# A change to a kernel

A Trainium2 kernel in Tile. Each change is traced through the code before it is run; then its result is given, and at the end why.

## The inputs

From the reference program:

~~~python
D_MODEL = 1024
BATCH = 1
SEQ = 512
DEPTH = 1
GRID_W = 64
CTX_LEN = 256
N_MIXERS = 2
MIXER_DELTA = 0
MIXER_HYENA = 1
N_DELTA_LAYERS = (DEPTH - MIXER_DELTA + N_MIXERS - 1) // N_MIXERS
N_HYENA_LAYERS = (DEPTH - MIXER_HYENA + N_MIXERS - 1) // N_MIXERS
EPS = 1e-6
DN_HEAD_DIM = 128
DN_HEADS = D_MODEL // DN_HEAD_DIM
DN_INNER = DN_HEADS * DN_HEAD_DIM
DN_CONV = 5
DN_CHUNK = 64
DN_CHUNK_LOG2 = 6
DN_PROJ = 4 * DN_INNER + 4 * DN_HEADS
HY_WIDTH = D_MODEL
HY_SHORT = 3
HY_BANDS = 16
HY_EMB = 1 + 2 * HY_BANDS
HY_FF = 64
HY_FAST = 0.3
HY_SLOW = 1.5
HY_TARGET = 1e-2
PEER_HEADS = 8
PEER_NKEYS = 128
PEER_EXPERTS = PEER_NKEYS * PEER_NKEYS
PEER_DK = 256
PEER_TOPK = 16
PEER_BLOCK = 128
kernel_name = "hybrid_deltanet_hyena_peer_dit"
~~~

The reference program's inputs, by name, type and shape:

~~~text
x: float32 [1, 512, 1024]
c: float32 [1, 1024]
ctx: float32 [1, 256, 1024]
c_ctx: float32 [1024]
ada_w: float32 [1, 1024, 6144]
ada_b: float32 [1, 6144]
norm_g: float32 [1, 2, 1024]
dn_w_in: float32 [1, 1024, 4128]
dn_conv_w: float32 [1, 5, 3072]
dn_a_log: float32 [1, 2, 8]
dn_dt_bias: float32 [1, 2, 8]
dn_norm_g: float32 [1, 128]
dn_w_out: float32 [1, 1024, 1024]
hy_w_in: float32 [0, 1024, 3072]
hy_conv_w: float32 [0, 3, 3072]
hy_conv_b: float32 [0, 3072]
hy_f_w1: float32 [0, 33, 64]
hy_f_b1: float32 [0, 64]
hy_f_w2: float32 [0, 64, 64]
hy_f_b2: float32 [0, 64]
hy_f_w3: float32 [0, 64, 64]
hy_f_b3: float32 [0, 64]
hy_f_w4: float32 [0, 64, 4096]
hy_freq: float32 [0, 64]
hy_skip: float32 [0, 2, 1024]
hy_w_out: float32 [0, 1024, 1024]
peer_w_q: float32 [1, 1024, 2048]
peer_keys: float32 [1, 8, 2, 128, 128]
peer_u: float32 [1, 16384, 1024]
peer_v: float32 [1, 16384, 1024]
final_g: float32 [1024]
~~~

## The kernel

This version passes the check below. Parts that the changes do not touch are left out, as marked.

~~~python
from contextlib import ExitStack
import numpy as np
import concourse.bass as bass
import concourse.tile as tile
from concourse import mybir
from concourse._compat import with_exitstack
F32 = mybir.dt.float32
F32R = mybir.dt.float32r
F16 = mybir.dt.float16
I32 = mybir.dt.int32
U32 = mybir.dt.uint32
AF = mybir.ActivationFunctionType
OP = mybir.AluOpType
AX = mybir.AxisListType
PSUM = bass.MemoryType.PSUM
DRAM = bass.MemoryType.DRAM
P = 128
D = 1024
NC = D // P
TL = 512
TC = 256
H = 8
EPS = 1e-6
NEG = -30000.0
NKEY = 128
TOPK = 16
NBLK = 128
SEG = ((0, 1, 16), (1, 1, 8), (2, 2, 5), (4, 4, 3), (8, 8, 1))
NCAND = sum(n * w for _, n, w in SEG)
GSC = 2.0 ** 15
# ... lines 31 to 38 stand in the diff
FIN = 100
LAST = 3
VA = 2
RATE = (0.85, 2.8)
WB = (2, 3)
NG = 2
NS2 = 6
# ... lines 46 to 53 stand in the diff
HOLD = 4
MK = (6, 2)
LQ = 5
LH = 10
ER = False
PI = (0, 0)
PS = (0, 0)
CONSTS = ("ident", "le", "ge", "ones", "iota", "half")
CONSTS_R = ("gt", "lt", "ident", "negf", "negb")
def const_array():
# ... lines 64 to 66 left out
    parts = {
        "ident": (m == i).astype(f),
# ... lines 69 to 72 left out
        "ones": np.ones((P, P), f),
        "negf": np.where(i >= m, 0.0, NEG).astype(f),
        "negb": np.where(i <= m, 0.0, NEG).astype(f),
        "iota": np.broadcast_to(i, (P, P)).astype(f),
        "half": np.where(m % 32 < 16, 1.0 - i % 2, i % 2).astype(f)[:, :2],
    }
    return [np.ascontiguousarray(np.concatenate([parts[k] for k in ks], axis=1)) for ks in (CONSTS, CONSTS_R)]
# ... lines 80 to 87 stand in the diff
        raw = self.tp.tile([P, len(CONSTS_R), P], F32, name="raw", tag="big", bufs=1)
        nc.scalar.dma_start(raw, a["constr"].rearrange("p (n i) -> p n i", i=P))
        cr = cst.tile([P, len(CONSTS_R), P], F32R, name="cr")
        nc.vector.tensor_copy(cr, raw)
        self.strict_r, self.ident_r, self.neg_r = cr[:, 0:2], cr[:, 2, :], cr[:, 3:5]
        self.incl = (C["le"], C["ge"])
        self.strict = tuple(cr[:, i, :].bitcast(F32) for i in range(2))
        self.cw = cst.tile([P, 24, 5], F32, name="cw")
        nc.scalar.dma_start(self.cw, a["convw"])
        self.dnng = cst.tile([P, 1], F32, name="dnng")
        nc.scalar.dma_start(self.dnng, a["dnng"])
        al = cst.tile([P, 16], F32, name="al")
        nc.scalar.dma_start(al, a["alog"].partition_broadcast(P))
        self.dtb = cst.tile([P, 16], F32, name="dtb")
        nc.scalar.dma_start(self.dtb, a["dtb"].partition_broadcast(P))
        self.wba = cst.tile([P, NC, 32], F32, name="wba")
        nc.scalar.dma_start(self.wba, a["wba"])
        self.nega = al
    def tmp(self, name, tag, bufs, shape=(P, 512), dt=F32):
        return self.tp.tile(list(shape), dt, name=name, tag=tag, bufs=bufs)
    def sh(self, name, shape=(P, 512)):
        return self.tmp(name, "sh", self.nsh, shape)
    def junk(self):
# ... lines 111 to 118 stand in the diff
        return self.psum("pw", 2)
    def mods_rows(self, i, w, rows):
        nc = self.nc
        mp = self.pk()
        for k in range(NC):
            nc.tensor.matmul(mp[0:2, :], self.c2[:, k, :], w[:, k, :], start=k == 0, stop=k == NC - 1)
        nc.scalar.copy(rows[:, i], mp[0:2, :])
    def mods_turn(self, rows):
        mt = self.pw()
        for q in range(4):
            for m in range(2):
                o = (q * 2 + m) * 2
                self.nc.tensor.matmul(mt[:, o:o + 2], rows[:, m, q * P:(q + 1) * P], self.C["ident"][0:2, 0:2], start=q + m == 0,
                                      stop=True, skip_group_check=True)
        self.mods_end(slice(0, 4), slice(0, 2), mt[:, 0:16].rearrange("p (c m s) -> p c m s", m=2, s=2))
    def mods_dots(self, w, cb2, s_, junk):
# ... lines 135 to 138 left out
        self.mods_end(slice(4, 8), slice(s_, s_ + 1), self.ma[:, 4:8, :, s_:s_ + 1])
    def mods_end(self, cs, ss, src):
        nc, ma, ns = self.nc, self.ma, ss.stop - ss.start
        nc.vector.tensor_tensor(ma[:, cs, :, ss], src, self.adab[:, 0:2, cs].rearrange("p m c -> p c m")[:, :, :, None].to_broadcast([P, 4, 2, ns]),
                                op=OP.add)
        nc.vector.scalar_tensor_tensor(ma[:, cs, 1, ss], ma[:, cs, 1, ss], 1.0, self.ng[:, 0, cs, None].to_broadcast([P, 4, ns]),
                                       op0=OP.add, op1=OP.mult)
    def mods_rest(self, cb, i):
        nc, mod = self.nc, self.mod
# ... lines 148 to 155 left out
    def norm_sq(self, src, T, c):
        sq = self.tmp("sq", "hn", NB["hn"])
# ... lines 158 to 160 left out
        self.nc.tensor.matmul(st[:, :T], self.C["ones"], sq[:, :T], start=c == 0, stop=c == NC - 1)
    def norm_rs(self, st, T):
        nc = self.nc
        rs = self.sp.tile([P, TL], F32, name="rs")
# ... lines 165 to 180 left out
    def decays(self, ba_ps, nt, nm, res):
        nc, sp, C = self.nc, self.sp, self.C
        def small(name, dt=F32, cols=16):
            return self.tp.tile([P, nt, cols], dt, name=f"{name}_", bufs=1)
        f = lambda n, s: sp.tile(s, F32, name=f"{n}_{nm}")
        res.update(nt=nt, ssk=f("ssk", [P, nt, 8]), br2=f("br2", [P, 2, nt, 8]), br2k=f("br2k", [P, 2, nt, 8]), nrm=f("nrm", [P, nt, 8]))
# ... lines 187 to 225 left out
        for dr in range(2):
            gd = small(f"gd{dr}", cols=8)
            nc.vector.tensor_copy(gd, g[:, :, dr * 8:dr * 8 + 8])
            for q, lt in enumerate((self.incl[dr], self.strict[dr], C["ones"])):
                o = (q * 2 + dr) * n8
                nc.tensor.matmul(gp[:, o:o + n8], lt, gd.rearrange("p t h -> p (t h)"), start=first, stop=True,
                                 skip_group_check=True)
# ... lines 233 to 241 left out
    def w_load(self, src):
        w = self.wp.tile([P, NC, P], F32, name="w", tag="w", bufs=WB[0])
        self.nc.sync.dma_start(w, src)
        return w
    def w_split(self, w, to=None):
        nc = self.nc
        wh, wl = to or [self.wp.tile([P, NC, P], F32R, name=n, tag=n, bufs=WB[1]) for n in ("wh", "wl")]
        nc.scalar.copy(wh, w)
        nc.gpsimd.tensor_tensor(wl, w, wh.bitcast(F32), op=OP.subtract)
        return wh, wl
    def products(self, z, src, w, T):
        wh, wl = w
# ... lines 254 to 257 left out
    def project(self, src, w, T):
        z = self.pz()
        for _ in self.products(z, src, w, T):
            pass
        return z
    def conv(self, z, T, rows, ch, acc=None):
        nc, cw = self.nc, self.cw
        if acc is None:
            acc = self.tmp("acc", "acc", NB["acc"])
# ... lines 267 to 276 left out
    def to_tokens(self, src, nt):
        tr = self.pw()
        for t in range(nt):
            self.nc.tensor.transpose(tr[:, t * P:(t + 1) * P], src[:, t * P:(t + 1) * P], self.C["ident"])
# ... lines 281 to 289 left out
    def decay_rows(self, h, drs, g, tag="sh"):
        nc, nt = self.nc, g["nt"]
        rs = []
# ... lines 293 to 302 left out
    def decay_sums(self, rs, drs, g):
        nc, nt = self.nc, g["nt"]
        dp = self.pk() if nt == 2 else self.psum("aux", 1)
        w = nt * P
        for i, dr in enumerate(drs):
            o = dp[:, i * w:(i + 1) * w]
            nc.tensor.matmul(o, self.ident_r, self.neg_r[:, dr:dr + 1, :].to_broadcast([P, nt, P]), start=i == 0, stop=False,
                             skip_group_check=True)
            for n, r in enumerate(rs):
                nc.tensor.matmul(o, self.strict_of(r, dr),
                                 r[:, i * nt:(i + 1) * nt].rearrange("p t i -> p (t i)"), start=False, stop=n == len(rs) - 1,
                                 skip_group_check=True)
# ... lines 315 to 320 left out
        nc, nt = self.nc, g["nt"]
# ... lines 322 to 328 left out
    def inv_work(self, N, nf, pool):
        ws = pool.tile([P, 4096], F32, name="inv", tag="big", bufs=1)
        A, V = (ws[:, i * 1024:(i + 1) * 1024].rearrange("p (a b) -> p a b", b=32) for i in range(2))
        UT = ws[:, 2048:4096].rearrange("p (k x) -> p k x", x=64)
        Cc = ws[:, 2048:3072].rearrange("p (x k) -> p x k", k=32)
        return N, nf, A, V, UT, Cc, self.tp.tile([P, 256], F32, name="invT", bufs=2)
# ... lines 335 to 364 left out
    def inv_merge(self, N, nf, A, V, UT, Cc, T_):
        nc = self.nc
        W = A
# ... lines 368 to 435 left out
    def scan_unit(self, dr, t, g4, kT, kn, vn, U, inst, g, first=False, last=False, lat=None):
# ... lines 437 to 451 left out
        pp = self.pk()
# ... lines 453 to 464 left out
        if lat is not None:
            qp = self.pz()
            for h in hs:
                mm(qp, h, qT[:, h, tok], S[:, dr, h, :])
            for h in hs:
                if first_o:
                    nc.scalar.activation(o[:, t, h, :], qp[:, cl(h)], AF.Copy, scale=g["eG"][:, dr, t, h:h + 1])
                else:
                    nc.vector.scalar_tensor_tensor(o[:, t, h, :], qp[:, cl(h)], g["eG"][:, dr, t, h:h + 1], o[:, t, h, :],
                                                   op0=OP.mult, op1=OP.add)
        if not last:
            s_ps = self.pw() if lat is not None else self.psum("aux", 1)
            for h in hs:
                mm(s_ps, h, kn[:, t, h, :], v2[:, h % 4, :])
            for h in hs:
                if first:
                    nc.scalar.copy(S[:, dr, h, :], s_ps[:, cl(h)])
                else:
                    nc.vector.scalar_tensor_tensor(S[:, dr, h, :], S[:, dr, h, :], g["gl"][:, dr, t, h:h + 1], s_ps[:, cl(h)],
                                                   op0=OP.mult, op1=OP.add)
        yield
        if lat is not None:
            ap_ = self.pz()
            for h in hs:
                mm(ap_, h, qa[:, h, :], v1[:, h % 4, :])
            os_ = o[:, t, 4 * g4:4 * g4 + 4, :]
            nc.vector.tensor_tensor(os_, ap_.rearrange("p (h v) -> p h v", v=P), os_, op=OP.add)
            yield
    def run(self):
        nc, a, C, mod, ng, dram, tc = self.nc, self.a, self.C, self.mod, self.ng, self.dram, self.tc
# ... lines 495 to 504 stand in the diff
            kn_d = dram.tile([P, 4, H, P], F32, name="kn_d")
            qa_d = dram.tile([2, 4, P, H, P], F32, name="qa_d")
            gate_d = dram.tile([P, H, TL], F32, name="gate_d")
            ssq = sp.tile([P, 4, 8], F32, name="ssq")
            self.ma = sp.tile([P, NC, 2, 2], F32, name="ma")
            self.modh = sp.tile([P, 8, NC], F32, name="modh")
            self.nsh = NSH
            b1, r1, r2 = ExitStack(), ExitStack(), ExitStack()
            ub = pool(r1, "ub", 1, side="right")
            self.tp = pool(b1, "tb", 1)
            self.c2 = sp.tile([P, NC, 2], F32, name="c2")
            nc.sync.dma_start(self.c2, a["c2"])
            adaT = [unit("adaT", [P, 4, D]) for _ in range(2)]
            xT = unit("xT", [P, NC, TL])
            xcb = unit("xcb", [P, 4, D])
            xc = xcb[:, 0:2].rearrange("p a (c t) -> p (a c) t", t=TC)
            cb = sp.tile([P, D], F32, name="cb")
# ... lines 522 to 538 left out
            st_ = self.pw()
# ... lines 540 to 553 left out
            ws, st, stores, gc, gl = {}, [dict() for _ in jobs], [], {}, {}
# ... lines 555 to 557 left out
            def load(n):
                if n < nj:
                    kind, h = jobs[n]
                    ws[n] = self.w_load(a["w_in"][col[kind] + h])
                elif n < nj + NO:
                    ws[n] = self.w_load(a["w_out"][n - nj])
            def split(n):
                if n < nj + NO:
                    ws[n] = self.w_split(ws[n])
            def Pj(n):
                kind, h = jobs[n]
                g, T, rows, nt = geo(kind)
                st[n]["z"] = self.project(hc if kind[0] == "c" else hl, ws.pop(n), T)
            def taps(n):
                kind, h = jobs[n]
                g, T, rows, nt = geo(kind)
                if kind != "g":
                    st[n]["acc"] = self.conv(st[n]["z"], T, rows, col[kind] + h, kTc[:, h, :] if kind == "ck" else None)
            def silu(n):
                kind, h = jobs[n]
                g, T, rows, nt = geo(kind)
# ... lines 579 to 588 left out
            def grams(n):
                kind, h = jobs[n]
                g, T, rows, nt = geo(kind)
# ... lines 592 to 598 left out
            def B(n):
                kind, h = jobs[n]
                if kind == "q":
                    tr = st[n]["tr"] = self.pw()
                    for t in range(4):
                        nc.tensor.matmul(tr[:, t:t + 1], st[n]["sq"][:, t * P:(t + 1) * P], C["ones"][:, 0:1], start=t == 0, stop=True,
                                         skip_group_check=True)
# ... lines 606 to 609 left out
            def copies(n):
                kind, h = jobs[n]
                g, T, rows, nt = geo(kind)
                if kind == "g":
                    return
                tr = st[n]["tr"]
                if kind[-1] == "v":
                    if h == 0:
                        nc.scalar.activation(g["nrm"], g["ssk"], AF.Sqrt)
                    for t in range(nt):
                        nc.scalar.activation((vc if kind == "cv" else vn)[:, t, h, :], tr[:, t * P:(t + 1) * P], AF.Copy,
                                             scale=g["nrm"][:, t, h:h + 1])
# ... lines 622 to 630 left out
            def mats(n):
                kind, h = jobs[n]
                g, T, rows, nt = geo(kind)
# ... lines 634 to 651 left out
            rows = knc.rearrange("p t h d -> p (t h d)")[0:2, :].rearrange("p (i x) -> p i x", x=512)
# ... lines 653 to 655 left out
            pr = []
# ... lines 657 to 681 left out
            wp = [[self.tmp("w3", "st", NB["st"], (P, 4, P), F32R) for _ in range(2)] for _ in range(2)]
# ... lines 683 to 692 left out
            dec = self.decays(bac, 2, "c", gc)
# ... lines 694 to 706 left out
            units = [(dr, i, g4) for i in range(2) for dr in range(2) for g4 in range(2)]
# ... lines 708 to 735 left out
            for t in range(1, nj + 3):
# ... lines 737 to 804 left out
                if t == LH + 4:
                    self.norm_lo(hn.pop(7), TL, hl[0], hl[1], bal, 7)
                    N[0], N[1] = unit("Nf", [P, 32, P]), unit("Nb", [P, 32, P])
                    dec = self.decays(bal, 4, "l", gl)
                    next(dec)
                if t == LH + 5:
                    for _ in dec:
# ... lines 812 to 821 left out
                for t0, n, i0 in MODS:
# ... lines 823 to 825 left out
                if t >= 3:
                    load(t + 3)
            r3.close()
            b1.close()
            b3, b4 = ExitStack(), ExitStack()
            self.tp = pool(b3, "tb3", 1)
            uc = pool(b4, "uc", 1)
            self.nsh = NS2
            kT = unit("kT", [P, H, TL])
            o = unit("o", [P, 4, H, P])
            qT = uc.tile([P, H, TL], F32, name="qT")
# ... lines 837 to 843 stand in the diff
                    nc.sync.dma_start(kT[:, :, t * P:(t + 1) * P], k_d[:, :, t * P:(t + 1) * P])
                for t in t2:
                    nc.sync.dma_start(kn[:, t], kn_d[:, t])
                for t in t2:
                    nc.sync.dma_start(qT[:, :, t * P:(t + 1) * P], q_d[:, :, t * P:(t + 1) * P])
                load_qa(0, t2[0])
                load_qa(1, t2[1])
            sm = lambda n: sp.tile([P, 4, 8], F32, name=n)
            rq2, sso, sc, rq = sm("rq2"), sm("sso"), sm("sc"), sm("rq")
            nc.vector.tensor_scalar(ssq, ssq, EPS, float(P), op0=OP.add, op1=OP.mult)
            nc.vector.reciprocal(rq2, ssq)
            nc.scalar.activation(rq, rq2, AF.Sqrt)
            halves = (slice(1, 3), slice(0, 4, 3))
            def out_norm(r):
                for n, t in enumerate(range(4)[r]):
                    for h in range(H):
# ... lines 860 to 862 left out
                        else:
                            nc.scalar.activation(self.junk(), o[:, t, h, :], AF.Square, accum_out=sso[:, t, h:h + 1])
                nc.vector.tensor_tensor(sc[:, r], sso[:, r], rq2[:, r], op=OP.mult)
                nc.scalar.activation(sc[:, r], sc[:, r], AF.Sqrt, scale=1.0 / P, bias=self.eps_t)
                nc.vector.reciprocal(sc[:, r], sc[:, r])
                nc.vector.tensor_tensor(sc[:, r], sc[:, r], rq[:, r], op=OP.mult)
                for t in range(4)[r]:
                    nc.vector.tensor_tensor(o[:, t], o[:, t], sc[:, t, :, None].to_broadcast([P, H, P]), op=OP.mult)
            def gated(r, yv):
                gts = self.tmp("gt", "gt", 1, (P, H, 2, P))
                for n, t in enumerate(range(4)[r]):
                    nc.sync.dma_start(gts[:, :, n, :], gate_d[:, :, t * P:(t + 1) * P])
                for h in range(0, H, 2):
                    gt, y = gts[:, h:h + 2], self.sh("y")
                    tr = self.pw()
                    for i in range(2):
                        for n, t in enumerate(range(4)[r]):
                            nc.tensor.transpose(tr[:, (2 * i + n) * P:(2 * i + n + 1) * P], o[:, t, h + i, :], C["ident"])
                    nc.vector.scalar_tensor_tensor(y, tr, self.dnng, gt.rearrange("p h t i -> p (h t i)"), op0=OP.mult, op1=OP.mult)
                    hi, lo = (yv[:, i, h:h + 2, :].rearrange("p h t -> p (h t)") for i in range(2))
                    nc.scalar.copy(hi, y)
                    (nc.gpsimd if h % 4 else nc.vector).tensor_tensor(lo, y, hi.bitcast(F32), op=OP.subtract)
            yv = []
            for n in range(4):
                live = []
                for dr in range(2):
# ... lines 889 to 891 left out
                    for g4 in range(2):
                        live.append(self.scan_unit(dr, t, g4, kT, kn, vn, N[dr], t * 8, gl, last=n == 3,
                                                   lat=(qT, qas[dr, t], o, n < 2)))
                while live:
                    live = [u for u in live if next(u, 0) is None]
            for r in halves:
                if r is halves[1]:
                    b4.close()
                    r2.close()
                    b4, r4 = ExitStack(), ExitStack()
                    tb4, hp = pool(b4, "tb4", 1), pool(r4, "hp", 1, side="right")
                    wo = {n: ws.pop(nj + n) for n in range(NO)}
                    for n_ in range(NO, NC):
                        wo[n_] = self.w_split(self.w_load(a["w_out"][n_]),
                                              [tb4.tile([P, NC, P], F32R, name=k, bufs=NC - NO) for k in ("wH", "wL")])
                out_norm(r)
# ... lines 908 to 933 stand in the diff
    dbg = dbg or {}
    def dump(name, src):
        if name in dbg:
            nc.sync.dma_start(dbg[name], src)
    cst = ctx.enter_context(tc.tile_pool(reuse_waits="tile", name="cst", bufs=1))
    dram = ctx.enter_context(tc.tile_pool(reuse_waits="tile", name="dram", bufs=1, space=DRAM))
    cbuf = cst.tile([P, (len(CONSTS) - 1) * P + 2], F32, name="cbuf")
    nc.sync.dma_start(cbuf, a["consts"])
    C = {k: cbuf[:, n * P:min((n + 1) * P, 5 * P + 2)] for n, k in enumerate(CONSTS)}
    eps_t = cst.tile([P, 1], F32, name="eps_t")
    nc.vector.memset(eps_t, EPS)
    adab = cst.tile([P, 6, NC], F32, name="adab")
    nc.scalar.dma_start(adab, a["adab"])
    ng = cst.tile([P, 2, NC], F32, name="ng")
# ... lines 948 to 978 stand in the diff
    def project(self, out, w, sl, cs=range(NC)):
        for c in cs:
            for n, (i, x_) in enumerate(((0, self.xH), (0, self.xL), (1, self.xH))):
                self.nc.tensor.matmul(out, w[i][:, c, :], x_[:, c, sl], start=c == 0 and n == 0, stop=c == NC - 1 and n == 2)
                yield
    def u_load(self, b):
        if b < NBLK and b not in self.U:
            self.U[b] = self.load(self.a["uT"][b], [P, NC, P])
    def u_split(self, b, eng):
        if b < NBLK:
            self.U[b] = self.split(self.U[b], eng)
    def u_gelu(self, b):
        z = self.Z.pop(b)
        if b < NKEEP:
            ge = self.keep[:, b, :]
        else:
            ge = self.t2("ge")[:, :TD]
        self.nc.scalar.activation(ge, z, AF.Gelu)
        if NKEEP <= b < NPRE:
            self.nc.scalar.dma_start(self.pre_d[:, b - NKEEP, :], ge)
        return ge
    def u_pre(self):
        for b in range(NPRE):
            self.u_load(b + 3)
            self.u_split(b + 1, self.nc.gpsimd)
            self.Z[b] = self.ph()[:, :TD]
            for i, _ in enumerate(self.project(self.Z[b], self.U.pop(b), slice(TGA, TL))):
                if i == 8 and b:
                    self.u_gelu(b - 1)
                yield
        self.u_gelu(NPRE - 1)
    def pump(self, n):
        for _ in range(n):
            next(self.gen, None)
    def gather(self, k):
        nc, a = self.nc, self.a
        r = self.rows.tile([P, D], F32, name="row")
        nc.gpsimd.indirect_dma_start(out=r, out_offset=None, in_=a["u"] if k < P else a["v"],
                                     in_offset=bass.IndirectOffsetOnAxis(ap=self.idx[:, k % P:k % P + 1], axis=0))
        self.R[k] = r
    def consume(self, k):
        nc = self.nc
        r = self.R.pop(k)
        if k < P:
            nc.vector.scalar_tensor_tensor(r, r, 1.0, self.xg, op0=OP.mult, op1=OP.mult, accum_out=self.hid_g[:, k:k + 1])
            return
        k -= P
        if k == 0:
            nc.scalar.activation(self.coef, self.hid_g, AF.Gelu)
            nc.vector.tensor_tensor(self.coef, self.coef, self.gate_g, op=OP.mult)
            nc.vector.tensor_scalar(self.yg, r, self.coef[:, 0:1], None, op0=OP.mult)
        else:
            nc.vector.scalar_tensor_tensor(self.yg, r, self.coef[:, k:k + 1], self.yg, op0=OP.mult, op1=OP.add)
    def rows_step(self):
        if self.ng_ < 2 * P:
            self.gather(self.ng_)
        if self.ng_ >= 3:
            if self.ng_ - 3 < 2 * P:
                self.consume(self.ng_ - 3)
        self.ng_ += 1
    def run(self):
# ... lines 1040 to 1053 stand in the diff
            wg = w1.enter_context(tc.tile_pool(reuse_waits="tile", name="wg", bufs=1))
            psw = w1.enter_context(tc.tile_pool(reuse_waits="tile", name="psw", bufs=6, space=PSUM))
            py = lambda: psw.tile([P, 512], F32, name="py", tag="y")
            sel = wg.tile([P, 3, nt * P], F32, name="sel")
            with ExitStack() as w2:
# ... lines 1059 to 1110 stand in the diff
            wk = wt.tile([P, P], F32, name="wk")
            nc.vector.max(v[:, 0:8], src)
            nc.vector.match_replace(wk[:, :n], v[:, 0:8], src, -3.0e38)
            nc.vector.max(v[:, 8:16], wk[:, :n])
            nc.vector.max_index(ix[:, 0:8], v[:, 0:8], src)
            nc.vector.max_index(ix[:, 8:16], v[:, 8:16], wk[:, :n])
        def choose(n, sc):
            for t in range(nt):
                top16(sc[:, t * P:(t + 1) * P], P, val[:, t, n, :], idu[:, t, n, :])
            if n % 2 == 0:
                return
            cd = t2("cd", (P, nt, NCAND))
            off = 0
            for i0, ni, w in SEG:
                dst = cd[:, :, off:off + ni * w].rearrange("p t (i j) -> p t i j", j=w)
                nc.vector.tensor_tensor(dst, val[:, :, n - 1, i0:i0 + ni, None].to_broadcast([P, nt, ni, w]),
                                        val[:, :, n:n + 1, 0:w].to_broadcast([P, nt, ni, w]), op=OP.add)
                off += ni * w
            for t in range(nt):
                top16(cd[:, t, :], NCAND, tv[:, t, n // 2, :], pos[:, t, n // 2, :])
        Q, SC = {}, {}
        def scores(n):
            s_ps = py()
            for t in range(nt):
                nc.tensor.matmul(s_ps[:, t * P:(t + 1) * P], Q[n][:, t * P:(t + 1) * P], ky[:, n, :], start=t == 0, stop=True,
# ... lines 1136 to 1155 stand in the diff
            for _ in self.project(z, W.pop(n), slice(0, TL)):
                pass
            scores(n - 1)
# ... lines 1159 to 1164 stand in the diff
        self.pump(PUMP[0])
        choose(15, SC.pop(15))
        R = nt * H
        dec = wq.tile([P, 5, R * TOPK], F32, name="dec", tag="dec")
        gate_ = sel[:, 2]
# ... lines 1170 to 1176 stand in the diff
        nc.vector.tensor_tensor(gate3, f3(tv), f3(tv)[:, :, 0:1].to_broadcast([P, R, TOPK]), op=OP.subtract)
        nc.scalar.activation(gate_, gate_, AF.Exp)
        nc.vector.tensor_copy(v3(pf), f3(pos))
        nc.vector.tensor_scalar(ii, pf, -45.0, 0.0, op0=OP.add, op1=OP.max)
        for s in (16, 24, 29, 34, 37, 40, 43):
            nc.vector.scalar_tensor_tensor(ii, pf, float(s), ii, op0=OP.is_ge, op1=OP.add)
        self.pump(PUMP[1])
        ident16 = wq.tile([P, P], F16, name="ident16")
        nc.vector.tensor_copy(ident16, C["ident"])
        s_ps = (py(), py())
        pend = []
        def flush():
            for p_, k, t_ in pend:
                nc.tensor.matmul(s_ps[p_], ident16, t_, start=k == 0, stop=k == TOPK - 1)
            pend.clear()
        for p_, pick in ((0, ii), (1, jj)):
            if p_:
                nc.vector.tensor_tensor(jj, pf, ii, op=OP.subtract)
                for f, m in ((2.0, 16.0), (2.0, 8.0), (3.0, 6.0), (8.0, 8.0)):
                    nc.vector.tensor_scalar(t0, ii, f, m, op0=OP.mult, op1=OP.min)
                    nc.vector.tensor_tensor(jj, jj, t0, op=OP.subtract)
            tab = idf.rearrange("p t (h q) k -> p (t h) q k", q=2)[:, :, p_, :]
            for k in range(TOPK):
                t_ = wt.tile([P, R * TOPK], F16, name="pick", bufs=8)
                nc.vector.scalar_tensor_tensor(v3(t_), v3(pick), float(k), tab[:, :, k:k + 1].to_broadcast([P, R, TOPK]),
                                               op0=OP.is_equal, op1=OP.mult)
                pend.append((p_, k, t_))
# ... lines 1204 to 1214 left out
    def gates_phase(self, wg, es, py, sel):
        nc, C = self.nc, self.C
        nt = TL // P
        wt = es.enter_context(self.tc.tile_pool(reuse_waits="tile", name="wt3", bufs=2))
# ... lines 1219 to 1222 left out
        for t in range(1, nt):
            tr = py()
            for q in range(3):
                nc.tensor.transpose(tr[:, q * P:(q + 1) * P], sel[:, q, t * P:(t + 1) * P], C["ident"])
# ... lines 1227 to 1233 left out
        nb = TD // 4
        gps, ohs, Gs = {}, {}, None
        for q in range(nb + 2):
            if q < nb:
                l = []
                for r in range(4):
                    tok = q * 4 + r
                    oh = wt.tile([P, P], F16, name="ohb", bufs=12)
                    oa = wt.tile([P, 2, P], F16, name="oha", bufs=12)
                    if r < 2:
                        nc.vector.tensor_scalar(oh, iota, tT[:, 1, tok:tok + 1], None, op0=OP.is_equal)
                    elif r == 2:
                        nc.gpsimd.tensor_scalar(oh, iota, tT[:, 1, tok:tok + 1], None, op0=OP.is_equal)
                    else:
                        sq = wt.tile([P, P], F32, name="ohs", bufs=3)
                        nc.scalar.activation(sq, C["iota"], AF.Square, bias=tT[:, 4, tok:tok + 1])
                        nc.scalar.activation(oh, sq, AF.Relu, scale=-1.0, bias=1.0)
# ... lines 1251 to 1255 left out
            if 1 <= q <= nb:
                gp = gps[q - 1] = py()
                for r, (oh, oa) in enumerate(ohs.pop(q - 1)):
                    for w in range(2):
                        nc.tensor.matmul(gp[:, r * P:(r + 1) * P], oh, oa[:, w], start=r == 0 and w == 0, stop=w == 1,
                                         skip_group_check=True)
            if q >= 2:
# ... lines 1263 to 1269 stand in the diff
                    nc.scalar.dma_start(self.G_d[g], Gs)
            if q % GSTEP == GSTEP - 1:
                self.rows_step()
        self.pump(999)
    def experts_phase(self):
        nc, a, C, mod, t2 = self.nc, self.a, self.C, self.mod, self.t2
        nt = TL // P
        pool = lambda n, b, **k: self.pk.enter_context(self.tc.tile_pool(reuse_waits="tile", name=n, bufs=b, **k))
        vp, psy = pool("vp", 2), pool("psy", 1, space=PSUM)
        yp = [psy.tile([P, 512], F32, name=f"y{i}") for i in range(2 * (nt - 1))]
        va = a["v"].rearrange("(a b) d -> a b d", b=P)
        GT, V, CF, GE = {}, {}, {}, {}
# ... lines 1282 to 1288 stand in the diff
                V[b] = self.load(va[b], [P, D])
        def ge_load(b):
            if NKEEP <= b < NPRE:
                GE[b] = t2("ge")[:, :TD]
                nc.sync.dma_start(GE[b], self.pre_d[:, b - NKEEP, :])
        def coef(b):
            if b < NPRE:
                ge = self.keep[:, b, :] if b < NKEEP else GE.pop(b)
            else:
                ge = self.u_gelu(b)
            CF[b] = t2("cf")[:, :TD]
            nc.vector.tensor_tensor(v3(CF[b]), v3(ge), GT[b // GRP][:, :, b % GRP, :], op=OP.mult)
        def coef_split(b):
            ch = vp.tile([P, TD], F32R, name="ch", bufs=3)
            cl = vp.tile([P, TD], F32R, name="cl", bufs=3)
            nc.scalar.copy(ch, CF[b])
            nc.vector.tensor_tensor(cl, CF[b], ch.bitcast(F32), op=OP.subtract)
            CF[b] = ch, cl
        def v_split(b):
            if b < NBLK:
                V[b] = self.split(V[b], nc.vector)
        def u_mm(b):
            if NPRE <= b < NBLK:
                self.Z[b] = self.ph()[:, :TD]
                for _ in self.project(self.Z[b], self.U.pop(b), slice(TGA, TL)):
                    pass
        def y_mm(b, t):
            (ch, cl), (vh, vl) = CF[b], V[b]
            for w, (c_, v_) in enumerate(((ch, vh), (ch, vl), (cl, vh))):
# ... lines 1318 to 1326 left out
        coef(0)
        coef_split(0)
        coef(1)
        have = 0.0
        fin, fs = self.finish_prep(), []
        for b in range(NBLK):
            v_load(b + VA + 1)
            if b % GRP == 0:
                g_load(b // GRP + 1)
            ge_load(b + 3)
            if b + 3 >= NPRE:
                self.u_load(b + 3)
            u_mm(b + 1)
            for t in range(nt - 1):
                if t < nt - 2 or b < NBLK - LAST:
                    y_mm(b, t)
                if t < nt - 2 and b == NBLK - 1:
                    fs.append(self.finish(t + 1, yp))
                    next(fs[-1])
            if b + 1 < NBLK:
                if b + 1 not in CF:
                    coef(b + 1)
                coef_split(b + 1)
            if b + 2 < NPRE:
                coef(b + 2)
            if b + 2 > NPRE:
                self.u_split(b + 2, nc.vector)
            have += RATE[0] if b < NPRE else RATE[1]
            while have >= 1:
                self.rows_step()
                have -= 1
            v_split(b + VA)
            if b >= FIN:
                next(fin, None)
        for b in range(NBLK - LAST, NBLK):
            y_mm(b, nt - 2)
        next(fs[0])
        fs.append(self.finish(nt - 1, yp))
        next(fs[-1])
        next(fs[1])
        next(fs[2])
    def finish_prep(self):
        nc, a, C, mod = self.nc, self.a, self.C, self.mod
        nt = TL // P
        fin = self.pk.enter_context(self.tc.tile_pool(reuse_waits="tile", name="fin", bufs=1))
        self.bc = bc = fin.tile([P, 2, D], F32, name="bc")
        self.ssf = fin.tile([P, nt, 2], F32, name="ssf")
        nc.scalar.dma_start(bc[:, 1, :], a["fg"].partition_broadcast(P))
        self.hN = self.keep[:, :NKEEP, :].rearrange("p a b -> p (a b)")[:, :nt * D].rearrange("p (t d) -> p t d", d=D)
        hT = {}
        for c4 in range(0, NC, 4):
            m_ = self.t2("m_", (P, 4, P))
            nc.vector.tensor_copy(m_, mod[:, 5, c4:c4 + 4, None].to_broadcast([P, 4, P]))
            yield
            g_ps = self.ph()
            for c in range(4):
                nc.tensor.matmul(g_ps[:, c * P:(c + 1) * P], m_[:, c, :], C["ident"], start=c == 0, stop=True, skip_group_check=True)
            nc.scalar.copy(bc[:, 0, c4 * P:(c4 + 4) * P], g_ps)
        for t in range(nt):
            hT = fin.tile([P, NC, P], F32, name="hTt")
# ... lines 1387 to 1389 left out
            for c4 in range(0, NC, 4):
                tr = self.ph()
                for c in range(c4, c4 + 4):
                    nc.tensor.transpose(tr[:, (c - c4) * P:(c - c4 + 1) * P], hT[:, c, :], C["ident"])
# ... lines 1394 to 1397 left out
        for _ in self.finish(0, None):
# ... lines 1399 to 1401 left out
        y = self.yg if t == 0 else self.rows.tile([P, D], F32, name="row")
# ... lines 1403 to 1459 left out
~~~

## The check

Each version is built for the chip and then run in the instruction-level simulator with its race detector on. The run must end, and the outputs must be finite and agree with the reference within bounds. A version can fail by a data race, a semaphore race, a deadlock, NaN or inf, wrong values, a read of memory that it has not written, or a refusal by the build. The simulator fills memory that was never written with NaN and refuses most reads of bytes that still belong to an earlier tile. Tile gives a tile its slot at its first write; tiles of one tag take their slots in the order in which the code first writes them, while other ready work may be reordered; a deadlock over slots is found when the kernel is built.

## Change 1, to the kernel above

~~~diff
--- before.py
+++ after.py
@@ -31,8 +31,9 @@
 TGA = P
 TD = TL - TGA
 TG = 16
+NQP = 3
 NPRE = 60
-NKEEP = 12
+NKEEP = 15
 GRP = 8
 GSTEP = 4
 PUMP = (70, 30, 20, 8, 11)
@@ -46,8 +47,8 @@
 NQ = 2
 NSH = 2
 NB = dict(hn=3, acc=2, ko=2, st=3)
-MODS = ((25, 2, 0),)
-MO = (16, 64)
+MODS = ((25, 2, 0), (41, 4, 16))
+MO = (48, 64)
 SC = (16, 26, 4)
 SL = (50, 2)
 SCAN0 = 26
@@ -80,8 +81,9 @@
 def blk(b, w=32):
     return slice(w * b, w * b + w)
 class Trunk:
-    def __init__(self, tc, a, cst, dram, C, mod, ng, adab, eps_t, dump):
+    def __init__(self, tc, a, cst, dram, C, mod, ng, adab, eps_t, shared, dump):
         self.tc, self.nc, self.a = tc, tc.nc, a
+        self.unit, self.wp, self.pz = shared
         self.cst, self.dram, self.C, self.mod, self.ng, self.adab, self.eps_t, self.dump = cst, dram, C, mod, ng, adab, eps_t, dump
     def load_params(self):
         nc, cst, a, C = self.nc, self.cst, self.a, self.C
@@ -111,8 +113,6 @@
         return self.tp.tile([P, P], F32, name="junk2", bufs=2)
     def psum(self, tag, bufs):
         return self.ps.tile([P, 512], F32, name=tag, tag=tag, bufs=bufs)
-    def pz(self):
-        return self.psum("pz", 2)
     def pk(self):
         return self.psum("pk", 3)
     def pw(self):
@@ -495,10 +495,8 @@
         with ExitStack() as tk:
             pool = lambda es, n, b, **k: es.enter_context(tc.tile_pool(name=n, bufs=b, reuse_waits="tile", **k))
             self.sp = sp = pool(tk, "sp", 1)
-            uA = pool(tk, "uA", 4)
-            self.wp = pool(tk, "wp", 3)
             self.ps = pool(tk, "ps", 1, space=PSUM)
-            unit = lambda name, shape, dt=F32: uA.tile(shape, dt, name=name, tag="u")
+            unit = self.unit
             self.S = sp.tile([P, 2, H, P], F32, name="S")
             q_d = dram.tile([P, H, TL], F32, name="q_d")
             k_d = dram.tile([P, H, TL], F32, name="k_d")
@@ -837,7 +835,7 @@
             kn = uc.tile([P, 4, H, P], F32, name="kn")
             qas = {}
             def load_qa(dr, t):
-                qas[dr, t] = self.tmp("qar", "qar", NQ, (P, H, P))
+                qas[dr, t] = uc.tile([P, H, P], F32, name="qar", bufs=NQ)
                 nc.sync.dma_start(qas[dr, t], qa_d[dr, t])
             for t2 in ((0, 3), (1, 2)):
                 for t in t2:
@@ -908,26 +906,69 @@
                 yv.append(unit("y", [P, 2, H, 2 * P], F32R))
                 gated(r, yv[-1])
             self.dump("o", o)
-            x4 = lambda z: z.rearrange("p (t i) -> p t i", i=P)
+            x4 = x2 = lambda z: z.rearrange("p (t i) -> p t i", i=P)
             xr = {}
             for n in range(NC):
                 xr[n] = hp.tile([P, TL], F32, name="xr", bufs=NC)
                 nc.sync.dma_start(xr[n], a["xT"][:, n, :])
-            for r, y in zip(halves, yv):
+            W, zq = {}, {}
+            hH, hL = (unit(n, [P, NC, TL], F32R) for n in ("hH", "hL"))
+            small = unit("small", [P, 4096])
+            A2 = sp.tile([P, NC], F32, name="A2")
+            nc.vector.scalar_tensor_tensor(A2, mod[:, 4, :], 1.0, ng[:, 1, :], op0=OP.add, op1=OP.mult)
+            ht = lambda n: self.tmp(n, "hq", 6, (P, 2 * P))
+            def query(n, c, r):
+                for i, (w_, x_) in enumerate(((0, hH), (0, hL), (1, hH))):
+                    nc.tensor.matmul(x4(zq[n])[:, r], W[n][w_][:, c, :], x4(x_[:, c, :])[:, r], start=c == 0 and i == 0,
+                                     stop=c == NC - 1 and i == 2, skip_group_check=True)
+            for k, (r, y) in enumerate(zip(halves, yv)):
+                acc = None
                 for n in range(NC):
+                    if k and n < NQP:
+                        W[n] = self.w_load(a["w_q"][n])
                     z = self.pz()
                     for _ in self.products(z, (y[:, 0], y[:, 1]), wo[n], 2 * P):
                         pass
                     xh = x4(xr[n])[:, r]
                     nc.vector.scalar_tensor_tensor(xh, x4(z[:, :2 * P]), mod[:, 2, n:n + 1], xh, op0=OP.mult, op1=OP.add)
-                    if r is halves[1]:
+                    sq = ht("sq")
+                    nc.scalar.activation(x2(sq), xh, AF.Square)
+                    if n == 0:
+                        acc = sq
+                    else:
+                        nc.vector.tensor_tensor(acc, acc, sq, op=OP.add)
+                    if k:
                         nc.sync.dma_start(a["hT_d"][:, n, :], xr[n])
-                    elif n < 6:
-                        for i in range(MO[0] + 8 * n, min(MO[1], MO[0] + 8 * n + 8)):
+                    else:
+                        for i in range(48 + 2 * n, 50 + 2 * n):
                             self.mods_rest(cb, i)
+                st_ = self.psum("aux", 1)
+                nc.tensor.matmul(st_[:, :2 * P], C["ones"], acc, start=True, stop=True)
+                rs = ht("rs")
+                nc.scalar.activation(rs, st_[:, :2 * P], AF.Sqrt, scale=1.0 / D, bias=self.eps_t)
+                nc.vector.reciprocal(rs, rs)
+                if k:
+                    for n in range(NQP):
+                        W[n] = self.w_split(W[n])
+                        zq[n] = self.pk()
+                        for c in range(NC):
+                            query(n, c, halves[0])
+                for c in range(NC):
+                    xh = x4(xr[c])[:, r]
+                    t_ = ht("t_")
+                    nc.vector.scalar_tensor_tensor(x2(t_), xh, A2[:, c:c + 1], x2(rs), op0=OP.mult, op1=OP.mult)
+                    nc.scalar.activation(x4(hH[:, c, :])[:, r], x2(t_), AF.Identity, bias=mod[:, 3, c:c + 1])
+                    nc.vector.scalar_tensor_tensor(x4(hL[:, c, :])[:, r], x2(t_), mod[:, 3, c:c + 1], x4(hH[:, c, :])[:, r].bitcast(F32),
+                                                   op0=OP.add, op1=OP.subtract)
+                    if k:
+                        for n in range(NQP):
+                            query(n, c, r)
+            for n in range(NQP):
+                nc.scalar.copy(small[:, 2048 + n * 512:2560 + n * 512], zq[n])
             r4.close()
             b4.close()
             b3.close()
+        return hH, hL, small
 @with_exitstack
 def tile_kernel(ctx: ExitStack, tc: tile.TileContext, a, dbg=None):
     nc = tc.nc
@@ -948,31 +989,39 @@
     nc.scalar.dma_start(ng, a["ng"])
     mod = cst.tile([P, 8, NC], F32, name="mod")
     a = dict(a, hT_d=dram.tile([P, NC, TL], F32, name="hT_d"))
-    Trunk(tc, a, cst, dram, C, mod, ng, adab, eps_t, dump).run()
-    peer(tc, a, dram, C, mod, ng, eps_t, dump)
-def peer(tc, a, dram, C, mod, ng, eps_t, dump):
-    nc = tc.nc
-    with tc.manual_schedule(), ExitStack() as pk:
-        Peer(tc, a, dram, C, mod, ng, eps_t, pk).run()
+    units = ctx.enter_context(tc.tile_pool(reuse_waits="tile", name="units", bufs=4))
+    unit = lambda name, shape, dt=F32: units.tile(shape, dt, name=name, tag="u")
+    wp = ctx.enter_context(tc.tile_pool(reuse_waits="tile", name="wp", bufs=1))
+    psz = ctx.enter_context(tc.tile_pool(reuse_waits="tile", name="psz", bufs=2, space=PSUM))
+    shared = unit, wp, lambda: psz.tile([P, 512], F32, name="pz", tag="pz")
+    x = Trunk(tc, a, cst, dram, C, mod, ng, adab, eps_t, shared, dump).run()
+    peer(tc, a, dram, C, mod, eps_t, shared, x)
+def peer(tc, a, dram, C, mod, eps_t, shared, x):
+    with ExitStack() as pk:
+        Peer(tc, a, dram, C, mod, eps_t, shared, x, pk).run()
 class Peer:
-    def __init__(self, tc, a, dram, C, mod, ng, eps_t, pk):
-        self.tc, self.nc, self.a, self.C, self.mod, self.ng, self.eps_t, self.pk = tc, tc.nc, a, C, mod, ng, eps_t, pk
+    def __init__(self, tc, a, dram, C, mod, eps_t, shared, x, pk):
+        self.tc, self.nc, self.a, self.C, self.mod, self.eps_t, self.pk = tc, tc.nc, a, C, mod, eps_t, pk
+        self.unit, self.wp, self.ph = shared
+        self.xH, self.xL, self.small = x
         self.G_d = dram.tile([TD // TG, P, NBLK, TG], F32, name="G_d")
         self.pre_d = dram.tile([P, max(1, NPRE - NKEEP), TD], F32, name="pre_d")
         pool = lambda n, b, **k: pk.enter_context(tc.tile_pool(reuse_waits="tile", name=n, bufs=b, **k))
-        self.pp, self.wp, self.rows, self.tp = pool("pp", 1), pool("pw", 4), pool("pg", 4), pool("pt", 2)
-        self.psh = pool("psh", 2, space=PSUM)
+        self.wp2, self.pp, self.rows, self.tp = pool("pw", 1), pool("pp", 1), pool("pg", 4), pool("pt", 2)
+        self.nw = dict(w=0, wh=0, wl=0)
     def t2(self, name, shape=(P, 512), dt=F32):
         return self.tp.tile(list(shape), dt, name=name, tag="t2", bufs=6)
-    def ph(self):
-        return self.psh.tile([P, 512], F32, name="ph", tag="h")
+    def w_tile(self, name, shape, dt):
+        n = WB[name != "w"]
+        k = self.nw[name] % 4
+        self.nw[name] += 1
+        return (self.wp if k < n else self.wp2).tile(shape, dt, name=name, tag=name, bufs=n if k < n else 4 - n)
     def load(self, src, shape):
-        w = self.wp.tile(shape, F32, name="w")
+        w = self.w_tile("w", shape, F32)
         self.nc.sync.dma_start(w, src)
         return w
     def split(self, w, eng):
-        wh = self.wp.tile(w.shape, F32R, name="wh")
-        wl = self.wp.tile(w.shape, F32R, name="wl")
+        wh, wl = (self.w_tile(n, w.shape, F32R) for n in ("wh", "wl"))
         self.nc.scalar.copy(wh, w)
         eng.tensor_tensor(wl, w, wh.bitcast(F32), op=OP.subtract)
         return wh, wl
@@ -1040,14 +1089,11 @@
         nc, a, C, mod, pp, tc = self.nc, self.a, self.C, self.mod, self.pp, self.tc
         nt = TL // P
         self.U, self.Z, self.R, self.ng_ = {}, {}, {}, 0
-        self.xH = xH = pp.tile([P, NC, TL], F32R, name="xH")
-        self.xL = xL = pp.tile([P, NC, TL], F32R, name="xL")
-        self.xg = xg = pp.tile([P, D], F32, name="xg")
-        self.idx = pp.tile([P, P], I32, name="idx")
-        self.gate_g = pp.tile([P, P], F32, name="gate_g")
-        self.hid_g = pp.tile([P, P], F32, name="hid_g")
-        self.coef = pp.tile([P, P], F32, name="coef")
-        self.yg = yg = pp.tile([P, D], F32, name="yg")
+        sm = self.small
+        self.xg, self.yg = sm[:, 0:D], sm[:, D:2 * D]
+        self.idx = sm[:, 3584:3712].bitcast(I32)
+        self.gate_g, self.hid_g, self.coef = (sm[:, i:i + P] for i in (3712, 3840, 3968))
+        self.unit15 = self.unit("keys", [P, 4096])
         self.keep = pp.tile([P, NKEEP, TD], F32, name="keep")
         self.gen = self.u_pre()
         with ExitStack() as w1:
@@ -1059,52 +1105,20 @@
                 wq = w2.enter_context(tc.tile_pool(reuse_waits="tile", name="wq", bufs=1))
                 wt = w2.enter_context(tc.tile_pool(reuse_waits="tile", name="wt", bufs=2))
                 self.keys_phase(wq, wt, py, sel)
-            self.gates_phase(wg, w1, py, sel)
-        self.experts_phase()
+            with tc.manual_schedule():
+                self.gates_phase(wg, w1, py, sel)
+        with tc.manual_schedule():
+            self.experts_phase()
     def keys_phase(self, wq, wt, py, sel):
         nc, a, C, mod, t2 = self.nc, self.a, self.C, self.mod, self.t2
         nt = TL // P
-        hT = wq.tile([P, NC, TL], F32, name="hT2", tag="dec")
-        for c in range(NC):
-            nc.sync.dma_start(hT[:, c, :], a["hT_d"][:, c, :])
-        ky = wq.tile([P, 16, NKEY], F32, name="ky", tag="ky")
+        ky, val, idu = (self.unit15[:, i * 1024:(i + k) * 1024] for i, k in ((0, 2), (2, 1), (3, 1)))
+        v4 = lambda z: z.rearrange("p (t n k) -> p t n k", t=nt, n=16)
+        ky, val, idu = ky.rearrange("p (n k) -> p n k", n=16), v4(val), v4(idu.bitcast(U32))
         nc.sync.dma_start(ky, a["keys"])
         W = {}
-        for n in range(3):
+        for n in range(NQP, NQP + 3):
             W[n] = self.load(a["w_q"][n], [P, NC, P])
-        A2 = wq.tile([P, NC], F32, name="A2")
-        nc.vector.scalar_tensor_tensor(A2, mod[:, 4, :], 1.0, self.ng[:, 1, :], op0=OP.add, op1=OP.mult)
-        st = self.ph()
-        for c in range(NC):
-            sq = t2("sq")
-            nc.scalar.activation(sq, hT[:, c, :], AF.Square)
-            nc.tensor.matmul(st, C["ones"], sq, start=c == 0, stop=c == NC - 1)
-        for n in range(3):
-            W[n] = self.split(W[n], nc.gpsimd if n % 2 else nc.vector)
-        rs = t2("rs")
-        nc.scalar.activation(rs, st, AF.Sqrt, scale=1.0 / D, bias=self.eps_t)
-        nc.vector.reciprocal(rs, rs)
-        xg_ps = (py(), py())
-        zs = (self.ph(), self.ph(), py())
-        pr = [self.project(zs[n], W[n], slice(0, TL)) for n in range(3)]
-        xh = {}
-        for c in range(NC + 1):
-            if c < NC:
-                xh[c] = t2("xh")
-                nc.gpsimd.tensor_tensor(xh[c], hT[:, c, :], rs, op=OP.mult)
-                nc.vector.tensor_scalar(xh[c], xh[c], A2[:, c:c + 1], mod[:, 3, c:c + 1], op0=OP.mult, op1=OP.add)
-                nc.scalar.copy(self.xH[:, c, :], xh[c])
-            if c:
-                p = c - 1
-                nc.vector.tensor_tensor(self.xL[:, p, :], xh[p], self.xH[:, p, :].bitcast(F32), op=OP.subtract)
-                nc.tensor.transpose(xg_ps[p // 4][:, (p % 4) * P:(p % 4 + 1) * P], xh.pop(p)[:, 0:TGA], C["ident"])
-                for g in pr:
-                    for _ in range(3):
-                        next(g)
-        for q in range(2):
-            nc.scalar.copy(self.xg[:, q * 512:(q + 1) * 512], xg_ps[q])
-        val = wq.tile([P, nt, 16, TOPK], F32, name="val")
-        idu = wq.tile([P, nt, 16, TOPK], U32, name="idu")
         tv = wq.tile([P, nt, H, TOPK], F32, name="tv")
         pos = wq.tile([P, nt, H, TOPK], U32, name="pos")
         def top16(src, n, v, ix):
@@ -1136,20 +1150,17 @@
                                  skip_group_check=True)
             SC[n] = t2("sc")
             nc.scalar.copy(SC[n], s_ps)
-        for n in range(3):
-            Q[n] = t2("qp")
-            nc.scalar.copy(Q[n], zs[n])
-        for n in (3, 4):
-            W[n] = self.load(a["w_q"][n], [P, NC, P])
-        W[3] = self.split(W[3], nc.gpsimd)
-        for n in (0, 1):
+        for n in range(NQP):
+            Q[n] = self.small[:, 2048 + n * 512:2560 + n * 512]
+        W[NQP] = self.split(W[NQP], nc.gpsimd)
+        for n in range(NQP - 1):
             scores(n)
             choose(n, SC.pop(n))
-        for n in range(3, 16):
-            if n + 2 < 16:
-                W[n + 2] = self.load(a["w_q"][n + 2], [P, NC, P])
+        for n in range(NQP, 16):
+            if n + 3 < 16:
+                W[n + 3] = self.load(a["w_q"][n + 3], [P, NC, P])
             else:
-                self.u_load(n + 2 - 16)
+                self.u_load(n + 3 - 16)
             if n + 1 < 16:
                 W[n + 1] = self.split(W[n + 1], nc.gpsimd)
             z = self.ph()
@@ -1159,6 +1170,13 @@
             Q[n] = t2("qp")
             nc.scalar.copy(Q[n], z)
             choose(n - 1, SC.pop(n - 1))
+        for c4 in range(0, NC, 4):
+            xs = t2("xs", (P, 4, TGA))
+            nc.gpsimd.tensor_tensor(xs, *(z[:, c4:c4 + 4, 0:TGA].bitcast(F32) for z in (self.xH, self.xL)), op=OP.add)
+            tr = py()
+            for c in range(4):
+                nc.tensor.transpose(tr[:, c * P:c * P + P], xs[:, c, :], C["ident"])
+            nc.scalar.copy(self.xg[:, c4 * P:(c4 + 4) * P], tr)
         self.u_load(2)
         self.u_split(0, nc.gpsimd)
         scores(15)
@@ -1170,7 +1188,7 @@
         pf, ii, t0, jj = (dec[:, i] for i in range(4))
         v3 = lambda z: z.rearrange("p (r k) -> p r k", k=TOPK)
         f3 = lambda z: z.rearrange("p t h k -> p (t h) k")
-        idf = wq.tile([P, nt, 16, TOPK], F32, name="idf", tag="ky")
+        idf = self.unit15[:, 0:1024].rearrange("p (t n k) -> p t n k", t=nt, n=16)
         sm1 = wq.tile([P, R, 1], F32, name="sm1")
         nc.vector.tensor_copy(idf, idu)
         gate3 = v3(gate_)
@@ -1263,7 +1281,7 @@
                 p = q - 2
                 g, i = divmod(p, TG // 4)
                 if i == 0:
-                    Gs = wt.tile([P, NBLK, TG], F32, name="Gs")
+                    Gs = self.unit15[:, g % 2 * 2048:][:, :2048].rearrange("p (a x) -> p a x", x=TG)
                 nc.scalar.activation(Gs[:, :, i * 4:i * 4 + 4].rearrange("p a t -> p t a"),
                                      gps.pop(p).rearrange("p (t a) -> p t a", t=4), AF.Copy, scale=1.0 / GSC)
                 if i == TG // 4 - 1:
@@ -1282,7 +1300,10 @@
         v3 = lambda z: z.rearrange("p (t x) -> p t x", x=TG)
         def g_load(g):
             if g < NBLK // GRP:
-                GT[g] = vp.tile([P, TD // TG, GRP, TG], F32, name="Gt")
+                if g % 2:
+                    GT[g] = vp.tile([P, TD // TG, GRP, TG], F32, name="Gt", bufs=1)
+                else:
+                    GT[g] = self.unit15[:, :TD * GRP].rearrange("p (t a x) -> p t a x", a=GRP, x=TG)
                 nc.sync.dma_start(GT[g], self.G_d[:, :, g * GRP:(g + 1) * GRP, :].rearrange("t b a x -> b t a x"))
         def v_load(b):
             if b < NBLK:
~~~

### Trace

1. Hunks in order.
- Constants: `NQP = 3`, `NKEEP` 12 to 15, `MODS` and `MO` re-split.
- `Trunk.__init__` receives `unit`, `wp`, `pz`; `pz` leaves `self.ps`; pools `uA` and `wp` leave the trunk.
- `qar` moves from `self.tp` to `uc`.
- Output loop: tag `hq` (6 slots of 1 KiB), units `hH`, `hL`, `small`, three weights `W[n]`, banks `zq[n]` from tag `pk`, `st_` from `aux`.
- `tile_kernel`: outer pools `units` (4), `wp`, `psz` (2 banks).
- `Peer`: `wp2`, counter `nw`, `w_tile`; `idx`, `gate_g`, `xg` and `yg` become slices of `small`; `unit15` holds keys, `val`, `idu`, `idf`, `Gs` and half of the `Gt` tiles.
- `keys_phase`: norm and first queries removed, load lead 3, `xg` built from `xH + xL`; `manual_schedule` narrowed.

2. Modulations. (25,2,0) with 8 trips gives indices 0..15, and (41,4,16) with 8 trips gives 16..47. The tail `range(48 + 2 * n, 50 + 2 * n)` for n = 0..7 gives 48..63. No index is dropped from the 64. Are `mod[:,4]` ready for `A2` and `mod[:,3]` for `hH` and `hL`? The body of `mods_rest` is left out; four rows of 16 indices would put rows 3 and 4 at 16..47, but this rests on unprinted lines.

3. Does `acc = sq` jam `hq`? It holds one of 6 slots while seven more `sq` pass. The former `keys_phase` held `rs` in a 6-slot tag while eight `xh` tiles, each reading `rs`, passed through it. Slots therefore come from whatever is free, and `sq` number 6 takes a released one. The same holds for `rs` beside eight `t_`.

4. PSUM. `ps` keeps pw 2, pk 3 and aux 1, and `psz` has 2: eight banks. Three `zq` fill pk. `query` starts a second group in the same bank at c = 0 for `slice(0,4,3)`. Does that lose the first half? The Trainium skill's PSUM page states that `first_mm` clears bits, not data. The first half (tiles 1 and 2) had already finished all 24 matmuls and is not added to again. Tiles 0 and 3 overwrite first, then add. The values stand.

5. Units. `y0` and `y1` are written in `gated`, and the last read of `o` is there too. `hH` and `hL` follow, with `kT`, the `N` units and `o` released. `small` is first written after both product loops and needs `y0` gone. `keys` needs `y1` gone. No cycle. In `small`, xg is 0:1024, yg 1024:2048, queries 2048:3584, idx 3584:3712, and the rest ends at 4096. In `unit15`, ky is 0:2048, val 2048:3072, idu 3072:4096. `idf` overwrites ky after `scores(15)` in code, within one tile, so the overlap is a tracked dependency.

6. Trunk weights: `W[2]` is a third raw load while tag `w` has two slots. It waits for `w_split(W[0])`, which is later in code. That split needs `wo[0]`'s products and nothing from the sync queue behind the load. The stores to `hT_d` may queue behind it, but no part of the split reads them. No manual schedule encloses the printed trunk code, so other ready work may go ahead. This closes.

7. `w_tile`. For "w", `n = WB[False] = 2`: k = 0, 1 go to `wp` with 2 slots, and k = 2, 3 to `wp2` with 2 slots. For wh and wl n = 3: three slots in `wp`, one in `wp2`. Formerly four slots formed one free set; now a request is tied to one pool by its count modulo 4. Question: can a long-lived tile occupy a pool that a later count is sent to?

8. Count the raw loads. `for n in range(NQP, NQP + 3)` gives W3..W5, counts 0..2. The loop with `n + 3 < 16`, n = 3..12, gives W6..W15, counts 3..12. Then n = 13, 14, 15 load U0, U1, U2 at counts 13, 14, 15, and the later `self.u_load(2)` finds 2 in `self.U` and does nothing. Hence U_b has count b + 13. In `u_pre`, b = 0 loads U3 (count 16, k = 0), b = 30 loads U33 (46, k = 2), b = 58 loads U61 (74, k = 2), and b = 59 loads U62 (75, k = 3).

9. Who releases U61 and U62? `u_pre` splits up to `u_split(b + 1)` with b = 59, that is U60. `self.pump(999)` exhausts the generator before the experts. There the split is `if b + 2 > NPRE: self.u_split(b + 2, nc.vector)`, first at b = 59 for U61 and at b = 60 for U62. Both raw tiles stay live from the end of the gates phase to those trips. With k = 2 and k = 3 they are exactly the two `w` slots of `wp2`.

10. The expert loads. `v_load` calls `self.load(va[b], [P, D])`, which goes through `w_tile`. The opening loads are left out, but four successive counts visit k = 0, 1, 2, 3 whatever the opening trips are. From count 76: V0 has k = 0 and V1 has k = 1, both in `wp`; V2 has k = 2 and goes to `wp2`, where no slot is free. V2 waits for the split of U61 in trip 59.

11. Can trip 59 be reached? Trip 0 runs `v_split(0 + VA)` on V2, and trip 2 runs `y_mm` with V2 on the tensor queue. The split of U61 stands behind trip 0's V2 copy on the scalar queue and its subtraction on the vector queue, inside `tc.manual_schedule()`. V2's load needs U61's release, U61's split stands behind V2's split, and V2's split needs V2's load. The cycle is closed. The former four-slot set held U61, U62 and two V tiles, which was just enough.

12. The wh/wl side, assuming two opening V splits: 13 W, then U0..U60 at 13..73, V0 and V1 at 74 and 75. V125 falls at 264, U126 at 265, V126 at 266, U127 at 267 and V127 at 268. `wp` then holds V125, V126 and V127, three of three, with U126 already read and U127 in `wp2`. This side would fit.

13. Weighing: the space total has unprinted terms and shows no certain overflow. The modulation rows are only an unprinted dependence. The `w` slots give a cycle fixed by program counts on every schedule: V2's load waits for a slot that only a much later split frees. The forecast is that the build reports a deadlock over the slots of tag `w` in pool `pw`.

Verdict before the run: it deadlocks (chance of passing: 4 in 100).

### Result

The version deadlocked.

~~~text
DeadlockException: Deadlock detected!
Tile row_12680 (needed by I-12683, InstDMACopy from kernel.py::1065) is waiting for a slot of tag 'row' (without tag= or offset=, a tile's tag is its name) of pool 'pg' (bufs=4); all of that tag's slots are held by row_12029, row_12204, row_12386, row_12645.
Tile w_12568 (needed by I-12569, InstDMACopy from kernel.py::1021) is waiting for a slot of tag 'w' (without tag= or offset=, a tile's tag is its name) of pool 'pw' (bufs=2); all of that tag's slots are held by w_12475, w_12509.
If the tiles on a line above must be live at the same time, raise bufs= for their tag or give some of them another tag.
  line 1477, in kernel: with tile.TileContext(nc) as tc:
~~~

## Trying a fix

Steps 8 to 11 found it. In the message's second line `w_12475` and `w_12509` are U61 and U62, filling the two `w` slots of `pw`; `w_12568` is likely V2. The first line's four `row` tiles of `pg` wait for `consume`, behind V2's split on the vector queue. A repair must keep V loads out of `pw`.

~~~diff
--- before.py
+++ after.py
@@ -1012,11 +1012,12 @@
     def t2(self, name, shape=(P, 512), dt=F32):
         return self.tp.tile(list(shape), dt, name=name, tag="t2", bufs=6)
-    def w_tile(self, name, shape, dt):
+    def w_tile(self, name, shape, dt, k=None):
         n = WB[name != "w"]
-        k = self.nw[name] % 4
-        self.nw[name] += 1
+        if k is None:
+            k = self.nw[name] % 4
+            self.nw[name] += 1
         return (self.wp if k < n else self.wp2).tile(shape, dt, name=name, tag=name, bufs=n if k < n else 4 - n)
-    def load(self, src, shape):
-        w = self.w_tile("w", shape, F32)
+    def load(self, src, shape, k=None):
+        w = self.w_tile("w", shape, F32, k)
         self.nc.sync.dma_start(w, src)
         return w
@@ -1033,5 +1034,5 @@
     def u_load(self, b):
         if b < NBLK and b not in self.U:
-            self.U[b] = self.load(self.a["uT"][b], [P, NC, P])
+            self.U[b] = self.load(self.a["uT"][b], [P, NC, P], 2 if b > NPRE else None)
     def u_split(self, b, eng):
         if b < NBLK:
@@ -1308,5 +1309,5 @@
         def v_load(b):
             if b < NBLK:
-                V[b] = self.load(va[b], [P, D])
+                V[b] = self.load(va[b], [P, D], 0)
         def ge_load(b):
             if NKEEP <= b < NPRE:
~~~

V tiles alternate over the two `w` slots of `wp`, each freed by the previous trip's split; U63 follows U61 in `pw`, split in trip 59. For `wh` and `wl` the count still fits: U60's split stays in `wp` until trip 59, leaving two slots there, and V4 needs only V2's, read in trip 2. The opening lines are unprinted, but need no more free slots than before. A race or wrong value hidden so far is the larger risk. Chance of passing: 66 in 100.

The patched version passed the check.

The run confirms that binding V loads to `wp` and U61 onward to `pw` breaks the cycle, and no second fault showed; it was not run on a chip. The patch cures the fault and keeps the early U loads and both pools, giving up only the rotation of the raw V tiles and of the raw U tiles from U61 on. "A repair must keep V loads out of `pw`" is too strong: by the same count, not loading U61 and U62 in `u_pre` would also leave its slots free for V loads. The opening lines were guessed at.

## Why change 1 failed

The rule is the message's: a first write waits for a slot of its own tag and pool, and a free slot in another pool does not help. In the kernel that passed before the change, `pool("pw", 4)` let any of four `w` slots serve, so two remained for V tiles while U61 and U62 waited for their late splits.

On a chip. The build stops while the instructions are being ordered, so no program exists and nothing reaches a chip.

The trace in hindsight. Steps 8 to 11 decided it: their counts of 74 and 75 for U61 and U62, then 78 for V2, recount correctly. Step 2 rested on the left-out `mods_rest`, and step 12 on two assumed opening splits; step 12 also did not weigh U60's split tiles, which stay in `wp` until trip 59. The trace did not forecast the `row` line. The build stop settled nothing about the PSUM and modulation doubts; the patched version passes with all of those lines unchanged.

To carry over. When one slot set is split between pools by a running count modulo its size, number the loads across the phase boundary and check whether tiles preloaded for a much later trip fill the pool that an earlier trip's load is bound to.
